# A change to a kernel

A Trainium2 kernel in Tile for eight cores. Each change is traced through the code before it is run; then its result is given, and at the end why.

## The inputs

From the reference program:

~~~python
D_MODEL = 2048
BATCH = 1
SEQ = 256
DEPTH = 1
CHUNK = 64
Q_BLOCK = 128
MIX_WIDTH = D_MODEL
EPS = 1e-6
MLA_HEADS = 8
MLA_Q_LORA = 512
MLA_KV_LORA = 256
MLA_NOPE = 128
MLA_ROPE = 64
MLA_V = 128
ROPE_BASE = 10000.0
SB_HEADS = 8
SB_DIM = 64
FOX_HEADS = 8
FOX_DIM = 64
IN_SIZES = (MLA_Q_LORA, MLA_KV_LORA, MLA_ROPE, 3 * SB_HEADS * SB_DIM, 3 * FOX_HEADS * FOX_DIM, FOX_HEADS)
IN_WIDTH = MLA_Q_LORA + MLA_KV_LORA + MLA_ROPE + 3 * SB_HEADS * SB_DIM + 3 * FOX_HEADS * FOX_DIM + FOX_HEADS
OUT_SIZES = (MLA_HEADS * MLA_V, SB_HEADS * SB_DIM, FOX_HEADS * FOX_DIM)
D_FF = 4 * D_MODEL
kernel_name = 'hybrid_mla_stickbreak_fox_block'
_drawn_inputs = setup_float32
def setup_float32(seed: int = 0) -> dict:
    key = jax.random.key(0)
    ks = jax.random.split(key, 20)
    n = jax.random.normal
    f32 = jnp.float32
    L, D = DEPTH, D_MODEL
    return {
        'x': n(ks[0], (BATCH, SEQ, D), f32),
        'c': n(ks[1], (BATCH, D), f32),
        'w_ada': n(ks[2], (L, D, 6 * D), f32) * (0.5 * D ** -0.5),
        'b_ada': n(ks[3], (L, 6 * D), f32) * 0.01,
        'norm_mix': 1.0 + 0.02 * n(ks[4], (L, D), f32),
        'w_in': n(ks[5], (L, D, IN_WIDTH), f32) * D ** -0.5,
        'q_norm': 1.0 + 0.02 * n(ks[6], (L, MLA_Q_LORA), f32),
        'w_uq': n(ks[7], (L, MLA_Q_LORA, MLA_HEADS * (MLA_NOPE + MLA_ROPE)), f32) * MLA_Q_LORA ** -0.5,
        'kv_norm': 1.0 + 0.02 * n(ks[8], (L, MLA_KV_LORA), f32),
        'w_ukv': n(ks[9], (L, MLA_KV_LORA, MLA_HEADS * (MLA_NOPE + MLA_V)), f32) * MLA_KV_LORA ** -0.5,
        'b_forget': 0.1 * n(ks[10], (L, FOX_HEADS), f32),
        'out_norm': 1.0 + 0.02 * n(ks[11], (L, MIX_WIDTH), f32),
        'w_out': n(ks[12], (L, MIX_WIDTH, D), f32) * MIX_WIDTH ** -0.5,
        'norm_ffn': 1.0 + 0.02 * n(ks[13], (L, D), f32),
        'w_ff1': n(ks[14], (L, D, D_FF), f32) * D ** -0.5,
        'w_ff2': n(ks[15], (L, D_FF, D), f32) * D_FF ** -0.5,
        'final_norm': 1.0 + 0.02 * n(ks[16], (D,), f32),
    }
def setup_float32(seed=0):
    import zlib
    import numpy as np
    out = dict(_drawn_inputs(seed))
    spreads = {}
    factors = {'b_ada': 2.997,
     'norm_mix': 8.0,
     'q_norm': 8.0,
     'kv_norm': 8.0,
     'b_forget': 8.0,
     'out_norm': 21.845,
     'norm_ffn': 16.76,
     'final_norm': 24.563}
    for name, (base, spread) in spreads.items():
        noise = np.random.default_rng([zlib.crc32(name.encode()), seed]).standard_normal(out[name].shape)
        drawn = base * np.exp(spread * noise) if base else spread * noise
        out[name] = __import__('jax').numpy.asarray(drawn.astype(out[name].dtype))
    for name, factor in factors.items():
        out[name] = (out[name] * factor).astype(out[name].dtype)
    return out
def setup_inputs():
    return {k: jnp.asarray(v).astype(jnp.bfloat16) for k, v in setup_float32(0).items()}
~~~

## The kernel

This version passes the check below. Parts that the changes do not touch are left out, as marked.

~~~python
from contextlib import ExitStack
import numpy as np
import concourse.bass as bass
import concourse.tile as tile
from concourse import mybir
CORES = ("core_a", "core_b", "hbm")
BF = mybir.dt.bfloat16
F16 = mybir.dt.float16
F32 = mybir.dt.float32
ACT = mybir.ActivationFunctionType
OP = mybir.AluOpType
AX = mybir.AxisListType
ET = mybir.EngineType
EPS = 1e-6
NEG = -1e30
def input_shard_spec():
    return {
        "w_uq": (None, None, CORES),
        "w_ukv": (None, None, CORES),
        "w_out": (None, None, CORES),
        "norm_mix": (None, CORES),
        "norm_ffn": (None, CORES),
        "w_ff1": (None, None, CORES),
        "w_ff2": (None, CORES, None),
        "final_norm": (CORES,),
        "b_forget": (None, CORES),
    }
def rope_table():
    pos = np.arange(256, dtype=np.float32)
    inv = np.float32(10000.0) ** (-np.arange(0, 64, 2, dtype=np.float32) / np.float32(64))
    ang = pos[:, None] * inv[None, :].astype(np.float32)
    c, s = np.cos(ang).T, np.sin(ang).T
    return np.concatenate([np.tile(c, (2, 1)), np.tile(s, (2, 1))], axis=1).astype(np.float32)
def gate_rows():
    m = np.zeros((8, 128), np.float16)
    m[np.arange(8), 120 + np.arange(8)] = 1.0
    return m
def kernel(tc: tile.TileContext, ins: dict, outs: list) -> None:
    nc = tc.nc
    out = outs[0]
    V, S, G, T = nc.vector, nc.scalar, nc.gpsimd, nc.tensor
    table = nc.inline_tensor(rope_table())
    gates = nc.inline_tensor(gate_rows())
    def mm(o, lhsT, rhs, start, stop):
        return T.matmul(o, lhsT, rhs, start=start, stop=stop, skip_group_check=True)
    with ExitStack() as late:
# ... lines 47 to 49 left out
        def sb(shape, dt, name):
            return sp.tile(shape, dt, name=name, tag=name)
        early = tc.sbuf_pool(name="early", bufs=1)
        ep = early.__enter__()
        def eb(shape, dt, name, tag=None, bufs=1):
            return ep.tile(shape, dt, name=name, tag=tag or name, bufs=bufs)
        def acc(name, shape=(128, 512), dt=F32):
            return pp.tile(list(shape), dt, name=name, tag="acc")
        def tmp(name, shape=(128, 512), dt=F32):
            return pp.tile(list(shape), dt, name=name, tag="tmp")
        S.preload_act_table_set("natural_log_exp_and_others")
        cb = sb([128, 16], BF, "cb")
        S.dma_start(out=cb[:], in_=ins["c"][0].rearrange("(p k) -> p k", k=16))
        vr = sb([14, 128], BF, "vr")
        S.dma_start(out=vr[0:2, :], in_=ins["norm_mix"][0].rearrange("(k p) -> k p", p=128))
        pid = nc.sync.partition_id()
        pid_v = nc.vector.partition_id()
        pid_g = nc.gpsimd.partition_id()
        chain = []
        def after(d, i):
            tc.add_manual_dep(d.ins, i.ins.name,
                              mybir.DependencyInfo(mybir.DependencyClass.Sync, mybir.DependencyReason.DATA),
                              reason="keeps the DMA queues free for an exchange")
        def ld(o, i, depth=4, hold=None):
            d = nc.sync.dma_start(out=o, in_=i)
            if len(chain) >= depth:
                after(d, chain[-depth])
            if hold is not None:
                after(d, hold)
            chain.append(d)
            return d
        xo = sb([128, 2, 256], BF, "xo")
        nc.sync.dma_start(out=xo[:], in_=ins["x"][0].rearrange("(t p) n -> p t n", p=128)[:, :, bass.ds(pid * 256, 256)])
        wada = ins["w_ada"][0].rearrange("(p k) n -> p k n", k=16)
        def ada_tile(blk):
            return eb([128, 16, 256], BF, f"wa{blk}", tag="wa", bufs=4)
        def ada_load(blk, k0=0, k1=16, step=4, **kw):
            for k in range(k0, k1, step):
                ld(wa[blk][:, k:k + step, :], wada[:, k:k + step, bass.ds(pid * 256 + blk * 2048, 256)], **kw)
        wa = {b: ada_tile(b) for b in (1, 0)}
        pid_s = nc.scalar.partition_id()
# ... lines 91 to 93 left out
        for k0, k1 in ((0, 8), (8, 13), (13, 16)):
# ... lines 95 to 101 left out
        wuq = sb([128, 4, 192], BF, "wuq")
        wukv = sb([128, 2, 256], BF, "wukv")
# ... lines 104 to 108 left out
        cs = sb([64, 512], F32, "cs")
        wo = sb([128, 16, 256], BF, "wo")
        w1 = sb([128, 8, 2, 1024], BF, "w1")
        w1src = ins["w_ff1"][0].rearrange("(r j p) n -> p r j n", p=128, j=2)
        w2a = sb([128, 8, 1024], BF, "w2a")
        w2src = ins["w_ff2"][0].rearrange("(k p) n -> p k n", p=128)
        def w2_load(dst, n):
            for k in (0, 2, 4, 6):
                ld(dst[:, k:k + 2, (n % 2) * 512:(n % 2) * 512 + 512], w2src[:, k:k + 2, n * 512:(n + 1) * 512])
        def w3_load(j, hold):
            for r0 in (0, 4):
                ld(w3[:, j, r0:r0 + 4, :], win[:, j, r0:r0 + 4, bass.ds(pid * 384 + 832, 384)], hold=hold)
                hold = None
        def loads_attention(hold):
            w3_load(1, hold)
            ld(wuq[:], ins["w_uq"][0].rearrange("(k p) n -> p k n", p=128))
            ld(wukv[:], ins["w_ukv"][0].rearrange("(k p) n -> p k n", p=128))
            nc.sync.dma_start(out=cs[:], in_=table[:, :])
            wa[2] = ada_tile(2)
            ada_load(2, 0, 8)
        def loads_rest(hold):
            ada_load(2, 8, 12, hold=hold)
            ada_load(2, 12, 16)
            wa[4] = ada_tile(4)
            ada_load(4)
            ld(wo[0:64, 8:16, :], ins["w_out"][0, 1024:1536, :].rearrange("(r p) n -> p r n", p=64))
            ld(wo[64:128, 8:16, :], ins["w_out"][0, 1536:2048, :].rearrange("(r p) n -> p r n", p=64))
            for r0 in (0, 4):
                ld(wo[:, r0:r0 + 4, :], ins["w_out"][0, r0 * 128:r0 * 128 + 512, :].rearrange("(r p) n -> p r n", p=128))
            wa[3] = ada_tile(3)
            ada_load(3)
        def loads_more(hold):
            for r in range(4):
                ld(w1[:, r, 0, :], w1src[:, r, 0, :], hold=hold)
                hold = None
        def loads_ffn(hold):
            for j in range(2):
                for r in range(4 - 4 * j, 8):
                    ld(w1[:, r, j, :], w1src[:, r, j, :], hold=hold)
                    hold = None
            w2_load(w2a, 0)
            w2_load(w2a, 1)
        def select(t, pat, base, mul, op, f):
            G.affine_select(out=t, in_=t, pattern=pat, compare_op=op, fill=f, base=base, channel_multiplier=mul)
        def const(shape, dt, name, fill, sel=()):
            t = sb(shape, dt, name)
            G.memset(t[:], fill)
            for a in sel:
                select(t[:], *a)
            return t
        a2s = sb([128, 8, 256], F16, "a2s")
        V.memset(a2s[:], 0.0)
        eps = sb([128, 1], F32, "eps")
# ... lines 162 to 164 left out
        ones = sb([128, 128], BF, "ones")
        V.memset(ones[:], 1.0)
        ident = const([128, 128], BF, "ident", 1.0, [([[-1, 128]], 0, 1, OP.is_equal, 0.0)])
# ... lines 168 to 171 left out
        pg = sb([128, 8, 256], F16, "pg")
# ... lines 173 to 176 left out
        ss_all = sb([8, 256], F32, "ss_all")
# ... lines 178 to 180 left out
        y_all = [t[:, :, 0:257] for t in yfin]
        fin = [t[:, :, 0:256] for t in yfin]
        shared = [ssx_all, *h_all, pg, ssp_all, a2r, ob_all, oa_all, ss_all, *rs_all, *ss3_all, *yfin]
        with tc.collective(replica_groups=[list(range(8))], sems=17, shared_outs=[t[:] for t in shared]) as cc:
            sems = list(cc.sems)
            def send(dst, src, repeat=None, rearrange=None):
                sem = sems.pop(0)
                inc = cc.remote_dma_broadcast_einops(dst, src, remote_sem=sem, repeat=repeat, rearrange=rearrange)
                cc.wait_inc(sem, inc, acquire=[dst])
            GATHER = "R p f -> S p R f"
            SCATTER = "R p S f -> S p R f"
# ... lines 192 to 203 left out
            nrev = const([128, 128], BF, "nrev", -1.0, [([[-1, 128]], 0, 1, OP.is_gt, 0.0)])
            ptri = sb([128, 256], F16, "ptri")
# ... lines 206 to 216 left out
            tsel = sb([8, 130], F32, "tsel")
# ... lines 218 to 221 left out
            keep3 = const([128, 384], BF, "keep3", 1.0)
            for lo in (0, 256):
                select(keep3[:, lo:lo + 128], [[1, 128]], 0, -1, OP.is_gt, 0.0)
# ... lines 225 to 232 left out
            def mod_steps(k0, k1):
                for k in range(k0, k1):
                    for j in range(4):
                        mm(mps[:, j:j + 1], wa[1 - j // 2][:, k, (j % 2) * 128:(j % 2) * 128 + 128], ca[:, k:k + 1],
                           k == 0 and j == 0, k == 15)
# ... lines 238 to 264 left out
            def bcol(b):
                return vc[:, 2 + b:14:6]
# ... lines 267 to 281 left out
            warm = tmp("warm")
# ... lines 283 to 298 left out
            KS = [(j, r) for j in range(2) for r in range(8)]
# ... lines 300 to 309 left out
            def p3_step(k, i):
                j, r = KS[k]
                mm(p3[i][:, 0:256], w3[:, j, r, i * 128:(i + 1) * 128], h_all[j][:, r, :], k == 0, k == 15)
# ... lines 313 to 324 left out
            wuqr = sb([128, 4, 64], BF, "wuqr")
            G.tensor_scalar(wuqr[:, :, 0:32], wuq[:, :, 160:192], -1.0, None, op0=OP.mult)
            G.tensor_copy(wuqr[:, :, 32:64], wuq[:, :, 128:160])
            def put(eng, pid_e, i, half):
                rows = slice(64 * half, 64 * half + 64)
                dst = a2s[rows, bass.ds((pid_e * 6 + 2 * i + half) & 7, 1), :]
                return (V.tensor_copy if eng is V else S.copy)(dst, p3[i][rows, 0:256].unsqueeze(1))
# ... lines 332 to 349 left out
            rkb = sb([128, 256], F32, "rkb")
            S.activation(rkb[:], st[:, 256:512], ACT.Ln, scale=4096.0 / 256, bias=eps[:])
            S.activation(rkb[:], rkb[:], ACT.Exp, scale=-0.5)
            rc = sb([128, 4], F32, "rc")
            S.activation(rc[:], st[:, 0:4], ACT.Ln, scale=4096.0 / 256, bias=eps[:])
            S.activation(rc[:], rc[:], ACT.Exp, scale=-0.5)
            fx = sb([128, 2], F32, "fx")
            V.tensor_scalar(fx[:], gt[:, 0:2], -64.0, nbf[:], op0=OP.mult, op1=OP.add)
            fa = sb([128, 2], F32, "fa")
# ... lines 359 to 361 left out
            vc2 = sb([128, 4], F32, "vc2")
            V.tensor_copy(vc2[:], vtp2[:, 0:4])
            r1 = tmp("r1", (64, 512))
            r2 = tmp("r2", (64, 512))
            kps = acc("kps")
            qps = acc("qps")
            vps = acc("vps")
            for k in range(4):
                mm(r1[:, 0:256], wuq[:, k, 128:192], pg[:, k, :], k == 0, k == 3)
            mm(r1[:, 256:512], ident[0:64, 0:64], pg[0:64, 6, :], False, True)
            for k in range(4):
                mm(r2[:, 0:256], wuqr[:, k, :], pg[:, k, :], k == 0, k == 3)
            mm(r2[:, 256:512], rot[:], pg[0:64, 6, :], False, True)
            for k in range(4):
                mm(qps[:, 0:256], wuq[:, k, 0:128], pg[:, k, :], k == 0, k == 3)
            for k in range(2):
                mm(kps[:, 0:256], wukv[:, k, 0:128], pg[:, 4 + k, :], k == 0, k == 1)
            ra = sb([64, 2, 256], F16, "ra")
            rb = sb([64, 2, 256], F16, "rb")
            rr = sb([64, 2, 256], F16, "rr")
            V.tensor_mul(ra[:], r1[:].rearrange("p (a n) -> p a n", a=2), cs[:, 0:256].unsqueeze(1).to_broadcast([64, 2, 256]))
            def got(t, p):
                e = ((p + 2) >> 3, (p >> 2) + 1, (((p + 6) >> 3) & 1) + 2)[t % 3]
                return a2r[:, bass.ds(e + 4 * (t // 3), 1), :].squeeze(1)
# ... lines 386 to 388 left out
            V.tensor_mul(rb[:], r2[:].rearrange("p (a n) -> p a n", a=2), cs[:, 256:512].unsqueeze(1).to_broadcast([64, 2, 256]))
            qnT = sb([128, 256], F16, "qnT")
            S.copy(qnT[:], qps[:, 0:256])
            V.tensor_scalar(k3[0][:], got(1, pid_v), 32.0, None, op0=OP.mult)
            V.tensor_scalar(q3[0][:], got(0, pid_v), 16.0, None, op0=OP.mult)
            V.tensor_add(rr[:], ra[:], rb[:])
            knT = sb([128, 256], F16, "knT")
            V.tensor_mul(knT[:], kps[:, 0:256], rkb[:])
            for i in range(2):
                G.tensor_copy(v3[i][:], got(3 * i + 2, pid_g))
            z = tmp("z")
            mm(z[:, 0:256], k3[0][:, 0:128], q3[0][:], True, False)
            mm(z[:, 256:384], k3[0][:, 128:256], q3[0][:, 128:256], False, False)
            ms_ = tmp("msc")
            for t, (lo, n) in enumerate(((0, 128), (128, 256))):
                qs = slice(t * 128, (t + 1) * 128)
                mm(ms_[:, lo + n - 128:lo + n], ident[:], mchunk[:], t == 0, False)
                mm(ms_[:, lo:lo + n], rr[:, 0, qs], rr[:, 1, 0:n], False, False)
                mm(ms_[:, lo:lo + n], qnT[:, qs], knT[:, 0:n], False, True)
            for t in range(2):
                for k in range(2):
                    mm(vps[:, t * 128:(t + 1) * 128], pg[:, 4 + k, t * 128:(t + 1) * 128], wukv[:, k, 128:256], k == 0 and t == 0, k == 1)
            qsc = sb([128, 2], F32, "qsc")
            V.tensor_scalar(qsc[:], rc[:, 0:4:2], float(4096 * 192.0 ** -0.5), None, op0=OP.mult)
            lf = sb([128, 2], F32, "lf")
            V.scalar_tensor_tensor(out=lf[:], in0=fx[:], scalar=0.0, in1=fa[:], op0=OP.max, op1=OP.add)
            V.tensor_scalar(k3[1][:], got(4, pid_v), 32.0, None, op0=OP.mult)
            lfh = sb([128, 2, 2], F16, "lfh")
            V.tensor_copy(lfh[:, 0, :], lf[:])
            V.tensor_scalar(q3[1][:], got(3, pid_v), 16.0, None, op0=OP.mult)
            V.tensor_sub(lfh[:, 1, :], lf[:], lfh[:, 0, :])
            fs = tmp("fs")
            mm(fs[:, 0:128], ident[:], mcaus[:], True, False)
            mm(fs[:, 256:384], ident[:], mcaus[:], False, False)
            for t, (lo, n) in enumerate(((0, 128), (128, 256))):
                mm(fs[:, lo:lo + n], q3[1][:, t * 128:(t + 1) * 128], k3[1][:, 0:n], False, False)
            for i in range(2):
                f0, f1 = (lfh[:, i, t:t + 1].to_broadcast([128, 128]) for t in range(2))
                mm(fs[:, 0:128], f0, ptri[:, 0:128], False, i == 1)
                mm(fs[:, 128:384], f0, ptri[:], False, False)
                mm(fs[:, 256:384], f1, ptri[:, 0:128], False, i == 1)
# ... lines 430 to 433 left out
            def sm_max(sc, scale, name):
                mx = sb([128, 2], F32, name + "mx")
                for t, (lo, n) in enumerate(((0, 128), (128, 256))):
                    V.reduce_max(mx[:, t:t + 1], sc[:, lo:lo + n], axis=AX.X)
                if scale is None:
                    V.tensor_scalar(mx[:], mx[:], -1.0, None, op0=OP.mult)
                else:
                    V.scalar_tensor_tensor(out=mx[:], in0=mx[:], scalar=-1.0, in1=scale[:], op0=OP.mult, op1=OP.mult)
                return mx
            def sm_exp(sc, mx, scale, name):
                sm = sb([128, 2], F32, name + "sm")
                pb = sb([128, 384], BF, name + "pb")
                for t, (lo, n) in enumerate(((0, 128), (128, 256))):
                    S.activation(pb[:, lo:lo + n], sc[:, lo:lo + n], ACT.Exp, bias=mx[:, t:t + 1],
                                 scale=1.0 if scale is None else scale[:, t:t + 1], accum_out=sm[:, t:t + 1])
                return pb, sm
            def sm_norm(pb, sm, name):
                rs = sb([128, 2], F32, name + "rs")
                V.reciprocal(rs[:], sm[:])
                for t, (lo, n) in enumerate(((0, 128), (128, 256))):
                    V.tensor_scalar(pb[:, lo:lo + n], pb[:, lo:lo + n], rs[:, t:t + 1], None, op0=OP.mult)
                pt = tmp(name + "pt", (128, 1024), BF)
                for i in range(3):
                    T.transpose(pt[:, i * 128:(i + 1) * 128], pb[:, i * 128:(i + 1) * 128], ident[:])
                pT = sb([128, 384], BF, name + "pT")
                V.tensor_copy(pT[:], pt[:, 0:384])
                return pT
            last_op = [None]
            def head_stat(o, onesm, name):
                so = sb([128, 256], BF, name + "so")
                S.square(so[:], o[:, 0:256])
                mm(o[:, 256:512], onesm[:], so[:], False, True)
            def head_norm(o, n, gcol, name):
                rn = sb([128, 256], F32, name + "rn")
                S.activation(rn[:], o[:, 256:512], ACT.Ln, scale=1.0 / n, bias=eps[:])
                S.activation(rn[:], rn[:], ACT.Exp, scale=-0.5)
                oT = sb([128, 256], BF, name + "oT")
                last_op[0] = V.scalar_tensor_tensor(out=oT[:], in0=o[:, 0:256], scalar=gcol, in1=rn[:], op0=OP.mult, op1=OP.mult)
                return oT
            ze = sb([128, 384], F32, "ze")
# ... lines 474 to 476 left out
            mmx = sm_max(ms_, qsc, "m")
            mpb, msum = sm_exp(ms_, mmx, qsc, "m")
            spf = sb([128, 384], F32, "spf")
            V.scalar_tensor_tensor(out=spf[:], in0=z[:, 0:384], scalar=0.0, in1=ze[:], op0=OP.max, op1=OP.add)
            spb = sb([128, 384], BF, "spb")
            G.tensor_mul(spb[:], spf[:], keep3[:])
            vm = sb([128, 2, 128], BF, "vm")
            vsc = sb([128, 4], F32, "vsc")
            V.tensor_scalar(vsc[:], rc[:], 64.0, None, op0=OP.mult)
            for t in range(2):
                S.mul(vm[:, t, :], vps[:, t * 128:(t + 1) * 128], vsc[:, 2 * t + 1:2 * t + 2])
            fmx = sm_max(fs, None, "f")
            mp2 = acc("mp2")
            def mod_cols(lo, w):
                for i in range(2):
                    for k in range(16):
                        mm(mp2[:, lo + i:lo + i + 1], w[:, k, i * 128:i * 128 + 128], ca[:, k:k + 1], lo + i + k == 0, k == 15)
            mod_cols(0, wa[2])
            for lo in (0, 256):
                mm(z[:, lo:lo + 128], ident[:], mstrict[:], False, False)
            mm(z[:, 0:384], nrev[:], spb[:], False, False)
            mm(z[:, 128:256], nones[:], spb[:, 256:384], False, True)
            fpb, fsum = sm_exp(fs, fmx, None, "f")
            for i in range(2):
                S.mul(vb[:, 2 * i:2 * i + 2, i * 64:i * 64 + 64], vtok[:, 2 * i:2 * i + 2, :], 64.0)
            mpT = sm_norm(mpb, msum, "m")
            V.tensor_sub(spf[:], z[:, 0:384], spf[:])
            ab = sb([128, 384], BF, "ab")
            S.activation(ab[:], spf[:], ACT.Exp)
            oa = acc("oa")
            mm(oa[:, 0:256], vm[:, 0, :], mpT[:, 0:256], True, False)
            mm(oa[:, 128:256], vm[:, 1, :], mpT[:, 256:384], False, True)
            head_stat(oa, ones, "m")
            fpT = sm_norm(fpb, fsum, "f")
            ob = acc("ob")
            mm(ob[:, 0:256], vb[:, 0, :], ab[:, 0:256], True, False)
            mm(ob[:, 128:256], vb[:, 1, :], ab[:, 256:384], False, False)
            mm(ob[:, 0:256], vb[:, 2, :], fpT[:, 0:256], False, False)
            mm(ob[:, 128:256], vb[:, 3, :], fpT[:, 256:384], False, True)
            oaT = head_norm(oa, 128, vc2[:, 0:1], "m")
            send(oa_all[:], oaT[:], repeat=GATHER)
            head_stat(ob, blk, "b")
            obT = head_norm(ob, 64, vc2[:, 1:2], "b")
            loads_more(last_op[0])
# ... lines 521 to 540 left out
            x2T = sb([128, 2, 256], F32, "x2T")
            sq2 = sb([128, 2, 256], BF, "sq2")
# ... lines 543 to 553 left out
            ssp = tmp("ssp")
            for j in range(2):
                mm(ssp[0:1, 0:256], ones[:, 0:1], sq2[:, j, :], j == 0, j == 1)
            ssr = sb([1, 256], F32, "ssr")
            V.tensor_copy(ssr[:], ssp[0:1, 0:256])
            send(ss_all[:], ssr[:], repeat="R p f -> S (R p) f")
            x2p = tmp("x2p")
            for t in range(2):
                for j in range(2):
                    T.transpose(x2p[:, t * 256 + j * 128:t * 256 + (j + 1) * 128], x2T[:, j, t * 128:(t + 1) * 128], identf[:])
# ... lines 564 to 566 left out
            def lb(shape, dt, name, off=None):
                if off is None:
                    off = cur[0]
                    cur[0] += (int(np.prod(shape[1:])) * (4 if dt == F32 else 2) + 63) // 64 * 64
                return lp.tile(shape, dt, name=name, tag=name, offset=off)
# ... lines 572 to 585 left out
            V.tensor_copy(x2[:], x2p[:].rearrange("p (t n) -> p t n", t=2))
            up = [(acc if f < 4 else tmp)(f"up{f}") for f in range(8)]
            for r in range(8):
                for f in range(8):
                    mm(up[f][:, 0:257], w1[:, r, 0, f * 128:(f + 1) * 128], y_all[0][:, r, :], r == 0, False)
            rfb = sb([128, 2, 128], F32, "rfb")
            for i in range(2):
                mm(up[6 + i][:, 257:385], ones8[:], ss_all[:, i * 128:(i + 1) * 128], False, True)
            for i in range(2):
                S.activation(rfb[:, i, :], up[6 + i][:, 257:385], ACT.Ln, scale=1.0 / 2048, bias=eps[:])
            S.activation(rfb[:], rfb[:], ACT.Exp, scale=-0.5)
            rfb = rfb[:].rearrange("p i n -> p (i n)")
            for f in range(8):
                for r in range(8):
                    mm(up[f][:, 0:257], w1[:, r, 1, f * 128:(f + 1) * 128], y_all[1][:, r, :], False, r == 7)
            bf = sb([128, 8], F32, "bf")
            uts = {}
            uts_ = [lb([128, 256], F32, f"ut{i}") for i in range(4)]
            for f in range(9):
                if f < 8:
                    ut = uts_[f % 2]
                    V.tensor_mul(ut[:], up[f][:, 0:256], rfb)
                    V.tensor_copy(bf[:, f:f + 1], up[f][:, 256:257])
                    ur = uts_[2 + f % 2]
                    S.activation(ur[:], ut[:], ACT.Relu, bias=bf[:, f:f + 1])
                    uts[f] = ur
                if f > 0:
                    V.tensor_mul(uT[:, f - 1, :], uts[f - 1][:], uts[f - 1][:])
            gmb = sb([128, 256], F32, "gmb")
            banks = [acc, tmp]
            def ff2_block(h, n, split=False):
                w, c = (w2a, w2b)[n // 2], (n % 2) * 512
                if not split:
                    fp = acc(f"fp{h}{n}")
                    for k in range(8):
                        mm(fp[:], uT[:, k, h * 128:(h + 1) * 128], w[:, k, c:c + 512], k == 0, k == 7)
                    src = fp[:].rearrange("p (s n) -> p s n", s=2)
                    V.tensor_copy(part[h][:, 2 * n:2 * n + 1, :], src[:, 0:1, :])
                    S.copy(part[h][:, 2 * n + 1:2 * n + 2, :], src[:, 1:2, :])
                    return
                for i in range(2):
                    fp = banks[i](f"fp{h}{n}{i}")
                    for k in range(8):
                        mm(fp[:, 0:256], uT[:, k, h * 128:(h + 1) * 128], w[:, k, c + i * 256:c + i * 256 + 256], k == 0, k == 7)
                    if i:
                        V.tensor_copy(part[h][:, 2 * n + i, :], fp[:, 0:256])
                    else:
                        S.copy(part[h][:, 2 * n + i, :], fp[:, 0:256])
# ... lines 634 to 662 left out
            def s3_of(h):
                s3 = sb([128, 1], F32, f"s3{h}")
                V.reduce_sum(s3[:], ss3_all[h][:], axis=AX.XY)
                S.activation(s3[:], s3[:], ACT.Ln, scale=1.0 / 2048, bias=eps[:])
                S.activation(s3[:], s3[:], ACT.Exp, scale=-0.5)
                return s3
# ... lines 669 to 678 left out
~~~

## The check

Each version is built for the chip and then run in the instruction-level simulator with its race detector on. The run must end, and the outputs must be finite and agree with the reference within bounds. A version can fail by a data race, a semaphore race, a deadlock, NaN or inf, wrong values, a read of memory that it has not written, or a refusal by the build. The simulator fills memory that was never written with NaN and refuses most reads of bytes that still belong to an earlier tile. Tile gives a tile its slot at its first write; tiles of one tag take their slots in the order in which the code first writes them, while other ready work may be reordered; a deadlock over slots is found when the kernel is built. The race detector takes semaphore waits and drains, with what follows from them, as order. Queue order serves between TensorE's matmuls and transposes, except in the row-tile case below; on another engine it does not order a compute instruction's write after an earlier compute instruction's read, whatever the distance. It also counts as data races, when nothing orders them, two engines on one PSUM bank and 32-partition quadrant, reads included; two matmuls from different row tiles of one tiling mode into one bank and quadrant; and two Pool instructions in which different Q7 cores both read or both write the same 16 partitions, the cores being counted from each operand's start partition. A wait on an engine's compute instruction covers its earlier compute instructions. Most reads of SBUF or PSUM bytes last written under another tensor's name are refused, padding included.

## Change 1, to the kernel above

~~~diff
--- before.py
+++ after.py
@@ -61,7 +61,6 @@
         cb = sb([128, 16], BF, "cb")
         S.dma_start(out=cb[:], in_=ins["c"][0].rearrange("(p k) -> p k", k=16))
         vr = sb([14, 128], BF, "vr")
-        S.dma_start(out=vr[0:2, :], in_=ins["norm_mix"][0].rearrange("(k p) -> k p", p=128))
         pid = nc.sync.partition_id()
         pid_v = nc.vector.partition_id()
         pid_g = nc.gpsimd.partition_id()
@@ -91,6 +90,7 @@
         bada = ins["b_ada"][0].rearrange("(b n) -> b n", b=6)
         for j in range(2):
             S.dma_start(out=vr[2 + 6 * j:8 + 6 * j, :], in_=bada[:, bass.ds(pid_s * 256 + j * 128, 128)])
+        S.dma_start(out=vr[0:2, :], in_=ins["norm_mix"][0].rearrange("(k p) -> k p", p=128))
         for k0, k1 in ((0, 8), (8, 13), (13, 16)):
             for b in (1, 0):
                 ada_load(b, k0, k1, k1 - k0, depth=99)
@@ -120,32 +120,33 @@
                 ld(w3[:, j, r0:r0 + 4, :], win[:, j, r0:r0 + 4, bass.ds(pid * 384 + 832, 384)], hold=hold)
                 hold = None
         def loads_attention(hold):
-            w3_load(1, hold)
-            ld(wuq[:], ins["w_uq"][0].rearrange("(k p) n -> p k n", p=128))
+            ld(wuq[:], ins["w_uq"][0].rearrange("(k p) n -> p k n", p=128), hold=hold)
             ld(wukv[:], ins["w_ukv"][0].rearrange("(k p) n -> p k n", p=128))
             nc.sync.dma_start(out=cs[:], in_=table[:, :])
             wa[2] = ada_tile(2)
             ada_load(2, 0, 8)
+        def wo_load(b, hold=None):
+            if b:
+                ld(wo[0:64, 8:16, :], ins["w_out"][0, 1024:1536, :].rearrange("(r p) n -> p r n", p=64), hold=hold)
+                ld(wo[64:128, 8:16, :], ins["w_out"][0, 1536:2048, :].rearrange("(r p) n -> p r n", p=64))
+                return
+            for r0 in (0, 4):
+                ld(wo[:, r0:r0 + 4, :], ins["w_out"][0, r0 * 128:r0 * 128 + 512, :].rearrange("(r p) n -> p r n", p=128))
         def loads_rest(hold):
             ada_load(2, 8, 12, hold=hold)
             ada_load(2, 12, 16)
+            wo_load(0)
             wa[4] = ada_tile(4)
             ada_load(4)
-            ld(wo[0:64, 8:16, :], ins["w_out"][0, 1024:1536, :].rearrange("(r p) n -> p r n", p=64))
-            ld(wo[64:128, 8:16, :], ins["w_out"][0, 1536:2048, :].rearrange("(r p) n -> p r n", p=64))
-            for r0 in (0, 4):
-                ld(wo[:, r0:r0 + 4, :], ins["w_out"][0, r0 * 128:r0 * 128 + 512, :].rearrange("(r p) n -> p r n", p=128))
+            wo_load(1)
             wa[3] = ada_tile(3)
-            ada_load(3)
-        def loads_more(hold):
-            for r in range(4):
-                ld(w1[:, r, 0, :], w1src[:, r, 0, :], hold=hold)
+        def w1_load(j, rs, hold=None):
+            for r in rs:
+                ld(w1[:, r, j, :], w1src[:, r, j, :], hold=hold)
                 hold = None
         def loads_ffn(hold):
-            for j in range(2):
-                for r in range(4 - 4 * j, 8):
-                    ld(w1[:, r, j, :], w1src[:, r, j, :], hold=hold)
-                    hold = None
+            w1_load(0, range(2, 8), hold)
+            w1_load(1, range(8))
             w2_load(w2a, 0)
             w2_load(w2a, 1)
         def select(t, pat, base, mul, op, f):
@@ -201,7 +202,7 @@
             mchunk = const([128, 128], BF, "mchunk", 0.0)
             G.memset(mchunk[0:64, 64:128], NEG)
             mstrict = const([128, 128], BF, "mstrict", 0.0, [([[1, 128]], 0, -1, OP.is_gt, NEG)])
-            nrev = const([128, 128], BF, "nrev", -1.0, [([[-1, 128]], 0, 1, OP.is_gt, 0.0)])
+            nrev = const([128, 128], BF, "nrev", -1.0, [([[-1, 128]], 0, 1, OP.is_ge, 0.0)])
             ptri = sb([128, 256], F16, "ptri")
             G.memset(ptri[:], 1.0)
             select(ptri[:, 0:128], [[1, 128]], 0, -1, OP.is_ge, 0.0)
@@ -214,14 +215,15 @@
             G.memset(blk[0:64, 0:64], 1.0)
             G.memset(blk[64:128, 64:128], 1.0)
             ones8 = const([8, 128], F32, "ones8", 1.0)
+            fones = const([128, 128], BF, "fones", 1.0)
+            G.memset(fones[:, 0:64], 0.0)
+            epsb = const([128, 1], F32, "epsb", EPS)
+            G.memset(epsb[64:128, :], 0.0)
             tsel = sb([8, 130], F32, "tsel")
             G.memset(tsel[:], 0.0)
             G.memset(tsel[0:4, 0:1], 0.5)
             G.memset(tsel[0:6, 1:130], 1.0)
             G.memset(tsel[0:4, 1:130], 0.0)
-            keep3 = const([128, 384], BF, "keep3", 1.0)
-            for lo in (0, 256):
-                select(keep3[:, lo:lo + 128], [[1, 128]], 0, -1, OP.is_gt, 0.0)
             vb = const([128, 4, 128], BF, "vb", 0.0)
             ce = sb([128, 16], F32, "ce")
             S.activation(ce[:], cb[:], ACT.Exp, scale=-1.0)
@@ -279,6 +281,7 @@
                 last = V.tensor_scalar(ho[:], xsT[:, j, :], modc[:, j:j + 1], modc[:, 2 + j:3 + j], op0=OP.mult, op1=OP.add)
                 send(h_all[j][:], ho[:], repeat=GATHER)
             w3_load(0, last)
+            w3_load(1, None)
             warm = tmp("warm")
             for i in range(15):
                 mm(warm[:, 0:256], ident16[:], a2s[:, 0, :], i == 0, i == 14)
@@ -347,6 +350,24 @@
                 mm(gt[:, t:t + 1], pg[:, 7, t * 128:(t + 1) * 128], gsel[:], t == 0, True)
             vtp2 = tmp("vtp2", (128, 1024), BF)
             T.transpose(vtp2[:, 0:4], vr2[:], ident[0:4, 0:4])
+            r1 = tmp("r1", (64, 512))
+            r2 = tmp("r2", (64, 512))
+            kps = acc("kps")
+            qps = acc("qps")
+            vps = acc("vps")
+            for k in range(4):
+                mm(r1[:, 0:256], wuq[:, k, 128:192], pg[:, k, :], k == 0, k == 3)
+            mm(r1[:, 256:512], ident[0:64, 0:64], pg[0:64, 6, :], False, True)
+            for k in range(2):
+                mm(kps[:, 0:256], wukv[:, k, 0:128], pg[:, 4 + k, :], k == 0, k == 1)
+            for k in range(4):
+                mm(qps[:, 0:256], wuq[:, k, 0:128], pg[:, k, :], k == 0, k == 3)
+            for k in range(4):
+                mm(r2[:, 0:256], wuqr[:, k, :], pg[:, k, :], k == 0, k == 3)
+            mm(r2[:, 256:512], rot[:], pg[0:64, 6, :], False, True)
+            for t in range(2):
+                for k in range(2):
+                    mm(vps[:, t * 128:(t + 1) * 128], pg[:, 4 + k, t * 128:(t + 1) * 128], wukv[:, k, 128:256], k == 0 and t == 0, k == 1)
             rkb = sb([128, 256], F32, "rkb")
             S.activation(rkb[:], st[:, 256:512], ACT.Ln, scale=4096.0 / 256, bias=eps[:])
             S.activation(rkb[:], rkb[:], ACT.Exp, scale=-0.5)
@@ -355,85 +376,74 @@
             S.activation(rc[:], rc[:], ACT.Exp, scale=-0.5)
             fx = sb([128, 2], F32, "fx")
             V.tensor_scalar(fx[:], gt[:, 0:2], -64.0, nbf[:], op0=OP.mult, op1=OP.add)
+            ra = sb([64, 2, 256], F16, "ra")
+            rb = sb([64, 2, 256], F16, "rb")
+            rr = sb([64, 2, 256], F16, "rr")
+            V.tensor_mul(ra[:], r1[:].rearrange("p (a n) -> p a n", a=2), cs[:, 0:256].unsqueeze(1).to_broadcast([64, 2, 256]))
+            knT = sb([128, 256], F16, "knT")
+            V.tensor_mul(knT[:], kps[:, 0:256], rkb[:])
+            qnT = sb([128, 256], F16, "qnT")
+            S.copy(qnT[:], qps[:, 0:256])
             fa = sb([128, 2], F32, "fa")
             S.activation(fa[:], fx[:], ACT.Abs)
             S.activation(fa[:], fa[:], ACT.Exp, scale=-1.0)
             S.activation(fa[:], fa[:], ACT.Ln, bias=one1[:])
-            vc2 = sb([128, 4], F32, "vc2")
-            V.tensor_copy(vc2[:], vtp2[:, 0:4])
-            r1 = tmp("r1", (64, 512))
-            r2 = tmp("r2", (64, 512))
-            kps = acc("kps")
-            qps = acc("qps")
-            vps = acc("vps")
-            for k in range(4):
-                mm(r1[:, 0:256], wuq[:, k, 128:192], pg[:, k, :], k == 0, k == 3)
-            mm(r1[:, 256:512], ident[0:64, 0:64], pg[0:64, 6, :], False, True)
-            for k in range(4):
-                mm(r2[:, 0:256], wuqr[:, k, :], pg[:, k, :], k == 0, k == 3)
-            mm(r2[:, 256:512], rot[:], pg[0:64, 6, :], False, True)
-            for k in range(4):
-                mm(qps[:, 0:256], wuq[:, k, 0:128], pg[:, k, :], k == 0, k == 3)
-            for k in range(2):
-                mm(kps[:, 0:256], wukv[:, k, 0:128], pg[:, 4 + k, :], k == 0, k == 1)
-            ra = sb([64, 2, 256], F16, "ra")
-            rb = sb([64, 2, 256], F16, "rb")
-            rr = sb([64, 2, 256], F16, "rr")
-            V.tensor_mul(ra[:], r1[:].rearrange("p (a n) -> p a n", a=2), cs[:, 0:256].unsqueeze(1).to_broadcast([64, 2, 256]))
+            V.tensor_mul(rb[:], r2[:].rearrange("p (a n) -> p a n", a=2), cs[:, 256:512].unsqueeze(1).to_broadcast([64, 2, 256]))
+            V.tensor_add(rr[:], ra[:], rb[:])
             def got(t, p):
                 e = ((p + 2) >> 3, (p >> 2) + 1, (((p + 6) >> 3) & 1) + 2)[t % 3]
                 return a2r[:, bass.ds(e + 4 * (t // 3), 1), :].squeeze(1)
             q3 = [sb([128, 256], F16, f"q3{i}") for i in range(2)]
             k3 = [sb([128, 256], F16, f"k3{i}") for i in range(2)]
             v3 = [sb([128, 256], F16, f"v3{i}") for i in range(2)]
-            V.tensor_mul(rb[:], r2[:].rearrange("p (a n) -> p a n", a=2), cs[:, 256:512].unsqueeze(1).to_broadcast([64, 2, 256]))
-            qnT = sb([128, 256], F16, "qnT")
-            S.copy(qnT[:], qps[:, 0:256])
+            lf = sb([128, 2], F32, "lf")
+            V.scalar_tensor_tensor(out=lf[:], in0=fx[:], scalar=0.0, in1=fa[:], op0=OP.max, op1=OP.add)
+            lfh = sb([128, 2, 2], F16, "lfh")
+            V.tensor_copy(lfh[:, 0, :], lf[:])
+            V.tensor_sub(lfh[:, 1, :], lf[:], lfh[:, 0, :])
+            qsc = sb([128, 2], F32, "qsc")
+            V.tensor_scalar(qsc[:], rc[:, 0:4:2], float(4096 * 192.0 ** -0.5), None, op0=OP.mult)
+            vsc = sb([128, 4], F32, "vsc")
+            V.tensor_scalar(vsc[:], rc[:], 64.0, None, op0=OP.mult)
+            vc2 = sb([128, 4], F32, "vc2")
+            V.tensor_copy(vc2[:], vtp2[:, 0:4])
+            vm = sb([128, 2, 128], BF, "vm")
+            for t in range(2):
+                S.mul(vm[:, t, :], vps[:, t * 128:(t + 1) * 128], vsc[:, 2 * t + 1:2 * t + 2])
             V.tensor_scalar(k3[0][:], got(1, pid_v), 32.0, None, op0=OP.mult)
             V.tensor_scalar(q3[0][:], got(0, pid_v), 16.0, None, op0=OP.mult)
-            V.tensor_add(rr[:], ra[:], rb[:])
-            knT = sb([128, 256], F16, "knT")
-            V.tensor_mul(knT[:], kps[:, 0:256], rkb[:])
+            S.mul(k3[1][:], got(4, pid_s), 32.0)
+            S.mul(q3[1][:], got(3, pid_s), 16.0)
             for i in range(2):
                 G.tensor_copy(v3[i][:], got(3 * i + 2, pid_g))
+            TILES = ((0, 128), (128, 256))
+            ms_ = tmp("msc")
+            fs = tmp("fs")
             z = tmp("z")
-            mm(z[:, 0:256], k3[0][:, 0:128], q3[0][:], True, False)
+            for t, (lo, n) in enumerate(TILES):
+                mm(ms_[:, lo + n - 128:lo + n], ident[:], mchunk[:], t == 0, False)
+                mm(fs[:, lo + n - 128:lo + n], ident[:], mcaus[:], t == 0, False)
+                mm(z[:, 256 * t:256 * t + 128], ident[:], mstrict[:], t == 0, False)
+            for t, (lo, n) in enumerate(TILES):
+                qs = slice(t * 128, (t + 1) * 128)
+                mm(ms_[:, lo:lo + n], qnT[:, qs], knT[:, 0:n], False, False)
+                mm(ms_[:, lo:lo + n], rr[:, 0, qs], rr[:, 1, 0:n], False, True)
+            for i in range(2):
+                f0, f1 = (lfh[:, i, t:t + 1].to_broadcast([128, 128]) for t in range(2))
+                mm(fs[:, 0:128], f0, ptri[:, 0:128], False, False)
+                mm(fs[:, 128:384], f0, ptri[:], False, False)
+                mm(fs[:, 256:384], f1, ptri[:, 0:128], False, False)
+            mm(z[:, 0:256], k3[0][:, 0:128], q3[0][:], False, False)
             mm(z[:, 256:384], k3[0][:, 128:256], q3[0][:, 128:256], False, False)
-            ms_ = tmp("msc")
-            for t, (lo, n) in enumerate(((0, 128), (128, 256))):
-                qs = slice(t * 128, (t + 1) * 128)
-                mm(ms_[:, lo + n - 128:lo + n], ident[:], mchunk[:], t == 0, False)
-                mm(ms_[:, lo:lo + n], rr[:, 0, qs], rr[:, 1, 0:n], False, False)
-                mm(ms_[:, lo:lo + n], qnT[:, qs], knT[:, 0:n], False, True)
-            for t in range(2):
-                for k in range(2):
-                    mm(vps[:, t * 128:(t + 1) * 128], pg[:, 4 + k, t * 128:(t + 1) * 128], wukv[:, k, 128:256], k == 0 and t == 0, k == 1)
-            qsc = sb([128, 2], F32, "qsc")
-            V.tensor_scalar(qsc[:], rc[:, 0:4:2], float(4096 * 192.0 ** -0.5), None, op0=OP.mult)
-            lf = sb([128, 2], F32, "lf")
-            V.scalar_tensor_tensor(out=lf[:], in0=fx[:], scalar=0.0, in1=fa[:], op0=OP.max, op1=OP.add)
-            V.tensor_scalar(k3[1][:], got(4, pid_v), 32.0, None, op0=OP.mult)
-            lfh = sb([128, 2, 2], F16, "lfh")
-            V.tensor_copy(lfh[:, 0, :], lf[:])
-            V.tensor_scalar(q3[1][:], got(3, pid_v), 16.0, None, op0=OP.mult)
-            V.tensor_sub(lfh[:, 1, :], lf[:], lfh[:, 0, :])
-            fs = tmp("fs")
-            mm(fs[:, 0:128], ident[:], mcaus[:], True, False)
-            mm(fs[:, 256:384], ident[:], mcaus[:], False, False)
-            for t, (lo, n) in enumerate(((0, 128), (128, 256))):
-                mm(fs[:, lo:lo + n], q3[1][:, t * 128:(t + 1) * 128], k3[1][:, 0:n], False, False)
-            for i in range(2):
-                f0, f1 = (lfh[:, i, t:t + 1].to_broadcast([128, 128]) for t in range(2))
-                mm(fs[:, 0:128], f0, ptri[:, 0:128], False, i == 1)
-                mm(fs[:, 128:384], f0, ptri[:], False, False)
-                mm(fs[:, 256:384], f1, ptri[:, 0:128], False, i == 1)
+            for t, (lo, n) in enumerate(TILES):
+                mm(fs[:, lo:lo + n], q3[1][:, t * 128:(t + 1) * 128], k3[1][:, 0:n], False, True)
             vtok = acc("vtok", (128, 8, 64))
             for i in range(2):
                 for t in range(2):
                     mm(vtok[:, 2 * i + t, :], v3[i][:, t * 128:(t + 1) * 128], fold[:], i + t == 0, True)
             def sm_max(sc, scale, name):
                 mx = sb([128, 2], F32, name + "mx")
-                for t, (lo, n) in enumerate(((0, 128), (128, 256))):
+                for t, (lo, n) in enumerate(TILES):
                     V.reduce_max(mx[:, t:t + 1], sc[:, lo:lo + n], axis=AX.X)
                 if scale is None:
                     V.tensor_scalar(mx[:], mx[:], -1.0, None, op0=OP.mult)
@@ -441,17 +451,12 @@
                     V.scalar_tensor_tensor(out=mx[:], in0=mx[:], scalar=-1.0, in1=scale[:], op0=OP.mult, op1=OP.mult)
                 return mx
             def sm_exp(sc, mx, scale, name):
-                sm = sb([128, 2], F32, name + "sm")
                 pb = sb([128, 384], BF, name + "pb")
-                for t, (lo, n) in enumerate(((0, 128), (128, 256))):
+                for t, (lo, n) in enumerate(TILES):
                     S.activation(pb[:, lo:lo + n], sc[:, lo:lo + n], ACT.Exp, bias=mx[:, t:t + 1],
-                                 scale=1.0 if scale is None else scale[:, t:t + 1], accum_out=sm[:, t:t + 1])
-                return pb, sm
-            def sm_norm(pb, sm, name):
-                rs = sb([128, 2], F32, name + "rs")
-                V.reciprocal(rs[:], sm[:])
-                for t, (lo, n) in enumerate(((0, 128), (128, 256))):
-                    V.tensor_scalar(pb[:, lo:lo + n], pb[:, lo:lo + n], rs[:, t:t + 1], None, op0=OP.mult)
+                                 scale=1.0 if scale is None else scale[:, t:t + 1])
+                return pb
+            def sm_t(pb, name):
                 pt = tmp(name + "pt", (128, 1024), BF)
                 for i in range(3):
                     T.transpose(pt[:, i * 128:(i + 1) * 128], pb[:, i * 128:(i + 1) * 128], ident[:])
@@ -459,65 +464,62 @@
                 V.tensor_copy(pT[:], pt[:, 0:384])
                 return pT
             last_op = [None]
-            def head_stat(o, onesm, name):
+            def weigh(o, v, w, first, final):
+                mm(o[:, 0:256], v(0), w[:, 0:256], first, False)
+                mm(o[:, 128:256], v(1), w[:, 256:384], False, final)
+            def head_stat(o, l, onesm, name):
                 so = sb([128, 256], BF, name + "so")
                 S.square(so[:], o[:, 0:256])
+                l2 = sb([128, 256], BF, name + "l2")
+                V.scalar_tensor_tensor(out=l2[:], in0=l, scalar=EPS, in1=l, op0=OP.mult, op1=OP.mult)
+                mm(o[:, 256:512], onesm[:], l2[:], False, False)
                 mm(o[:, 256:512], onesm[:], so[:], False, True)
-            def head_norm(o, n, gcol, name):
+            def head_norm(o, n, gcol, name, **kw):
                 rn = sb([128, 256], F32, name + "rn")
-                S.activation(rn[:], o[:, 256:512], ACT.Ln, scale=1.0 / n, bias=eps[:])
+                S.activation(rn[:], o[:, 256:512], ACT.Ln, scale=1.0 / n, **kw)
                 S.activation(rn[:], rn[:], ACT.Exp, scale=-0.5)
                 oT = sb([128, 256], BF, name + "oT")
                 last_op[0] = V.scalar_tensor_tensor(out=oT[:], in0=o[:, 0:256], scalar=gcol, in1=rn[:], op0=OP.mult, op1=OP.mult)
                 return oT
+            mmx = sm_max(ms_, qsc, "m")
+            mpb = sm_exp(ms_, mmx, qsc, "m")
             ze = sb([128, 384], F32, "ze")
             S.activation(ze[:], z[:, 0:384], ACT.Abs)
             S.activation(ze[:], ze[:], ACT.Exp, scale=-1.0)
             S.activation(ze[:], ze[:], ACT.Ln, bias=one1[:])
-            mmx = sm_max(ms_, qsc, "m")
-            mpb, msum = sm_exp(ms_, mmx, qsc, "m")
-            spf = sb([128, 384], F32, "spf")
-            V.scalar_tensor_tensor(out=spf[:], in0=z[:, 0:384], scalar=0.0, in1=ze[:], op0=OP.max, op1=OP.add)
-            spb = sb([128, 384], BF, "spb")
-            G.tensor_mul(spb[:], spf[:], keep3[:])
-            vm = sb([128, 2, 128], BF, "vm")
-            vsc = sb([128, 4], F32, "vsc")
-            V.tensor_scalar(vsc[:], rc[:], 64.0, None, op0=OP.mult)
-            for t in range(2):
-                S.mul(vm[:, t, :], vps[:, t * 128:(t + 1) * 128], vsc[:, 2 * t + 1:2 * t + 2])
             fmx = sm_max(fs, None, "f")
+            fpb = sm_exp(fs, fmx, None, "f")
             mp2 = acc("mp2")
             def mod_cols(lo, w):
                 for i in range(2):
                     for k in range(16):
                         mm(mp2[:, lo + i:lo + i + 1], w[:, k, i * 128:i * 128 + 128], ca[:, k:k + 1], lo + i + k == 0, k == 15)
+            mpT = sm_t(mpb, "m")
+            for i in range(2):
+                V.tensor_scalar(vb[:, 2 * i:2 * i + 2, i * 64:i * 64 + 64], vtok[:, 2 * i:2 * i + 2, :], 64.0, None, op0=OP.mult)
+            spb = sb([128, 384], BF, "spb")
+            V.scalar_tensor_tensor(out=spb[:], in0=z[:, 0:384], scalar=0.0, in1=ze[:], op0=OP.max, op1=OP.add)
+            oa = acc("oa")
+            ob = acc("ob")
+            sums = acc("sums")
+            weigh(oa, lambda t: vm[:, t, :], mpT, True, True)
+            weigh(sums[:, 0:256], lambda t: ones[:], mpT, True, True)
             mod_cols(0, wa[2])
-            for lo in (0, 256):
-                mm(z[:, lo:lo + 128], ident[:], mstrict[:], False, False)
             mm(z[:, 0:384], nrev[:], spb[:], False, False)
             mm(z[:, 128:256], nones[:], spb[:, 256:384], False, True)
-            fpb, fsum = sm_exp(fs, fmx, None, "f")
-            for i in range(2):
-                S.mul(vb[:, 2 * i:2 * i + 2, i * 64:i * 64 + 64], vtok[:, 2 * i:2 * i + 2, :], 64.0)
-            mpT = sm_norm(mpb, msum, "m")
-            V.tensor_sub(spf[:], z[:, 0:384], spf[:])
             ab = sb([128, 384], BF, "ab")
-            S.activation(ab[:], spf[:], ACT.Exp)
-            oa = acc("oa")
-            mm(oa[:, 0:256], vm[:, 0, :], mpT[:, 0:256], True, False)
-            mm(oa[:, 128:256], vm[:, 1, :], mpT[:, 256:384], False, True)
-            head_stat(oa, ones, "m")
-            fpT = sm_norm(fpb, fsum, "f")
-            ob = acc("ob")
-            mm(ob[:, 0:256], vb[:, 0, :], ab[:, 0:256], True, False)
-            mm(ob[:, 128:256], vb[:, 1, :], ab[:, 256:384], False, False)
-            mm(ob[:, 0:256], vb[:, 2, :], fpT[:, 0:256], False, False)
-            mm(ob[:, 128:256], vb[:, 3, :], fpT[:, 256:384], False, True)
+            S.activation(ab[:], z[:, 0:384], ACT.Exp)
+            fpT = sm_t(fpb, "f")
+            weigh(ob, lambda t: vb[:, 2 + t, :], fpT, True, False)
+            weigh(sums[:, 256:512], lambda t: fones[:], fpT, False, True)
+            weigh(ob, lambda t: vb[:, t, :], ab, False, True)
+            head_stat(oa, sums[:, 0:256], ones, "m")
             oaT = head_norm(oa, 128, vc2[:, 0:1], "m")
             send(oa_all[:], oaT[:], repeat=GATHER)
-            head_stat(ob, blk, "b")
-            obT = head_norm(ob, 64, vc2[:, 1:2], "b")
-            loads_more(last_op[0])
+            head_stat(ob, sums[:, 256:512], blk, "b")
+            obT = head_norm(ob, 64, vc2[:, 1:2], "b", bias=epsb[:])
+            ada_load(3, hold=last_op[0])
+            w1_load(0, range(2))
             send(ob_all[:], obT[:], repeat=GATHER)
             mod_cols(2, wa[4])
             ga = sb([128, 2], F32, "ga")
@@ -551,16 +553,6 @@
                 V.scalar_tensor_tensor(out=x2T[:, j, :], in0=xp[j][:, 0:256], scalar=ga[:, j:j + 1], in1=xoT[:, j, :],
                                        op0=OP.mult, op1=OP.add)
                 S.square(sq2[:, j, :], x2T[:, j, :])
-            ssp = tmp("ssp")
-            for j in range(2):
-                mm(ssp[0:1, 0:256], ones[:, 0:1], sq2[:, j, :], j == 0, j == 1)
-            ssr = sb([1, 256], F32, "ssr")
-            V.tensor_copy(ssr[:], ssp[0:1, 0:256])
-            send(ss_all[:], ssr[:], repeat="R p f -> S (R p) f")
-            x2p = tmp("x2p")
-            for t in range(2):
-                for j in range(2):
-                    T.transpose(x2p[:, t * 256 + j * 128:t * 256 + (j + 1) * 128], x2T[:, j, t * 128:(t + 1) * 128], identf[:])
             early.__exit__(None, None, None)
             lp = late.enter_context(tc.sbuf_pool(name="late", bufs=1, reuse_waits="tile"))
             cur = [16448 + 8192]
@@ -583,34 +575,48 @@
             uT = lb([128, 8, 256], BF, "uT")
             x2 = lb([128, 2, 256], F32, "x2")
             part = [lb([128, 8, 256], BF, f"part{h}") for h in range(2)]
-            V.tensor_copy(x2[:], x2p[:].rearrange("p (t n) -> p t n", t=2))
             up = [(acc if f < 4 else tmp)(f"up{f}") for f in range(8)]
-            for r in range(8):
-                for f in range(8):
-                    mm(up[f][:, 0:257], w1[:, r, 0, f * 128:(f + 1) * 128], y_all[0][:, r, :], r == 0, False)
+            def ff1(j, rs, fs_):
+                for r in rs:
+                    for f in fs_:
+                        mm(up[f][:, 0:257], w1[:, r, j, f * 128:(f + 1) * 128], y_all[j][:, r, :], j + r == 0, (j, r) == (1, 7))
+            F = range(8)
+            ff1(0, range(3), F)
+            ssr = sb([1, 256], F32, "ssr")
+            for t in range(2):
+                cols = slice(t * 128, (t + 1) * 128)
+                for j in range(2):
+                    mm(up[6 + t][0:1, 257:385], ones[:, 0:1], sq2[:, j, cols], False, j == 1)
+                V.tensor_copy(ssr[:, cols], up[6 + t][0:1, 257:385])
+            send(ss_all[:], ssr[:], repeat="R p f -> S (R p) f")
+            for t in range(2):
+                for j in range(2):
+                    u = up[2 * t + j][:, 257:385]
+                    mm(u, x2T[:, j, t * 128:(t + 1) * 128], identf[:], False, True)
+                    V.tensor_copy(x2[:, t, j * 128:(j + 1) * 128], u)
+            ff1(0, range(3, 8), F)
             rfb = sb([128, 2, 128], F32, "rfb")
             for i in range(2):
-                mm(up[6 + i][:, 257:385], ones8[:], ss_all[:, i * 128:(i + 1) * 128], False, True)
-            for i in range(2):
-                S.activation(rfb[:, i, :], up[6 + i][:, 257:385], ACT.Ln, scale=1.0 / 2048, bias=eps[:])
+                mm(up[4 + i][:, 257:385], ones8[:], ss_all[:, i * 128:(i + 1) * 128], False, True)
+            for i in range(2):
+                S.activation(rfb[:, i, :], up[4 + i][:, 257:385], ACT.Ln, scale=1.0 / 2048, bias=eps[:])
             S.activation(rfb[:], rfb[:], ACT.Exp, scale=-0.5)
             rfb = rfb[:].rearrange("p i n -> p (i n)")
-            for f in range(8):
-                for r in range(8):
-                    mm(up[f][:, 0:257], w1[:, r, 1, f * 128:(f + 1) * 128], y_all[1][:, r, :], False, r == 7)
+            ff1(1, range(4), F)
             bf = sb([128, 8], F32, "bf")
             uts = {}
-            uts_ = [lb([128, 256], F32, f"ut{i}") for i in range(4)]
+            uts_ = [lb([128, 256], F32, f"ut{i}") for i in range(6)]
             for f in range(9):
                 if f < 8:
-                    ut = uts_[f % 2]
+                    ff1(1, range(4, 8), [f])
+                    ut = uts_[f % 3]
                     V.tensor_mul(ut[:], up[f][:, 0:256], rfb)
                     V.tensor_copy(bf[:, f:f + 1], up[f][:, 256:257])
-                    ur = uts_[2 + f % 2]
+                    ur = uts_[3 + f % 3]
                     S.activation(ur[:], ut[:], ACT.Relu, bias=bf[:, f:f + 1])
                     uts[f] = ur
                 if f > 0:
-                    V.tensor_mul(uT[:, f - 1, :], uts[f - 1][:], uts[f - 1][:])
+                    (V if f % 2 == 0 else G).tensor_mul(uT[:, f - 1, :], uts[f - 1][:], uts[f - 1][:])
             gmb = sb([128, 256], F32, "gmb")
             banks = [acc, tmp]
             def ff2_block(h, n, split=False):
~~~

### Trace

1. The diff, hunk by hunk.
 - The `norm_mix` DMA into `vr[0:2]` moves behind the `b_ada` ones.
 - Loads are split anew: `wo_load`, `w1_load`, `ada_load(3)` after `last_op`, `w3_load(1, None)` earlier.
 - `nrev` uses `is_ge`. `fones` and `epsb` are new, `keep3` goes.
 - `r1`, `r2` (tmp) and `kps`, `qps`, `vps` (acc) are written before the reads of `st`, `gt`, `vtp2`.
 - Vector and Scalar work is reordered; `k3[1]`, `q3[1]` go to Scalar with `pid_s`.
 - Masks open the groups of `ms_`, `fs`, `z`.
 - Softmax is left unnormalised. `sums` (acc) holds the row sums, and `head_stat` adds EPS·l².
 - `ssp` and `x2p` go; their sums and transposes use columns 257:385 of the `up` banks.
 - ff1 is cut into pieces, `uts_` has six tiles, and Pool takes half of the squares.

2. Loads: is a slice lost? `w1_load(0, range(2))` gives r=0,1. `loads_ffn` gives j=0 r=2..7 and j=1 r=0..7, sixteen in all. `wo` still gets rows 0..3, 4..7 and both halves of 8..15. `wa[3]` is assigned in `loads_rest`, while `ada_load(3, hold=last_op[0])` now follows `obT`. It is the fifth tile of tag `wa` (order 1, 0, 2, 4, 3), so it takes the slot of `wa[1]`, whose readers are the early `mod_steps`. The hold is a Vector instruction that needs no `wa[3]`. No cycle shows. `vr[0:2]` is still written before the left-out reader.

3. Tag order in PSUM. `up` uses four acc and four tmp at once, so there are at least four of each. Can `r2` wait for a slot whose reader waits for `r2`? The readers of `st`, `gt`, `vtp2` (`rkb`, `rc`, `fx`, `vc2`) use only those tiles, constants and `nbf`, on Scalar and Vector. In data they need no later matmul, and with four tmp slots `st`, `vtp2`, `r1` and `r2` all fit at once. `ms_`, `fs`, `z` follow `r1`, `r2`, which are freed by `ra` and `rb`; those need `cs` alone besides. `mpt` and `fpt` then wait for tiles read by `vc2` and `mpb`, independent too. For acc, first writes go `kps`, `qps`, `vps`, `vtok`, `oa`, `sums`, `mp2`, `ob`. The last four wait for `knT`, `qnT`, `vm` and the `vb` copies. None of these needs one of the last four tiles, so this closes.

4. Written bits in the score banks. `ms_`: t=0 with start writes 0:128 and clears the bank; t=1 writes 256:384 where bits are clear. The `qnT` product for t=1 covers 128:384: it overwrites 128:256 and adds on 256:384. `fs`: `ptri` adds on 0:128, overwrites 128:256, adds on 256:384; the q·k products then add. `z`: masks at 0:128 and 256:384, then `k3·q3` adds on 0:128, overwrites 128:256, and adds on 256:384. All agree with the Trainium skill's PSUM page: a matmul without `first_mm` overwrites where the bit is clear.

5. Does dropping `keep3` break softplus? A masked `z` is about -1e30: Abs gives 1e30, Exp(-1e30)=0, Ln(1)=0, max(z,0)=0, so `spb` is 0. Finite. `nrev` with `is_ge` is -1 for i≥j, so the diagonal now supplies the -softplus(z) that `V.tensor_sub` supplied. It is rounded to bf16. With z near 100 the step is 0.5, so one weight may err by a factor near e^0.25. When one key dominates, the per-head norm cancels that factor; mixtures with a small z in front are few. A loss of precision, apparently small in the whole output.

6. Row sums. `weigh(sums[:, 0:256], ones, mpT, True, True)` clears the bank; the fox call has first=False on 256:512, clear bits, and overwrites, then adds on the last 128. `fones` columns 0:64 are zero, so partitions 0:64 of the fox sum are 0. There `epsb` is EPS; at 64:128 it is 0 and EPS·l² stands in. 64·EPS·l²·(1/64) matches the norm of o/l. For `oa`, `ones` sums 128 partitions and the scale is 1/128. `head_norm` for "m" has no bias, and its input is positive.

7. Operand legality of `V.scalar_tensor_tensor(out=l2[:], in0=l, ..., in1=l, ...)`. `l` is a slice of `sums`, so both tensor inputs lie in PSUM. The Trainium skill's PSUM page says VectorE takes at most one: the second is read as zeros and no error is reported. Consequence if zeros: `l2`=0 and the EPS term is gone. Partitions 0:64 of the fox part had 0 anyway and keep `epsb`. For MLA and fox, EPS=1e-6 is beside a mean square of v enlarged by a norm weight near 8 or an input norm near 8, so the change is far below bf16. Ln sees no zero there. Values survive either way; a refusal at build is possible, but no printed line shows one.

8. `epsb[64:128]` is a Pool memset from partition 64 after a full memset. By the core count from the start partition, different Q7 cores write 64:128. Is it ordered? Tile records the write-after-write on one tile and produces the needed waits; `blk[64:128, 64:128]` is the same kind of write nearby. `fones[:, 0:64]` starts at partition 0, same cores.

9. `up` banks. `ff1(0, range(3), F)` gives start at r=0 for every bank, clearing 257:385. The stat sums write partition 0 of `up[6]`, `up[7]`: the first overwrites, j=1 adds. That sets bits for the whole quadrant there, but `rfb` now uses `up[4]`, `up[5]`, untouched in those columns. The identity products use `up[0]`..`up[3]`, each once. So no stale addition. Vector reads against later ff1 writes in one bank are dependencies that Tile serialises. `ssr` has both halves before the send; `x2` gets all four blocks.

10. ff1 pieces: j=0 r 0..2, 3..7; j=1 r 0..3, then 4..7 per f, with stop at (1,7). `uts_`: f=0 uses 0 and 3, f=1 uses 1 and 4, f=3 reuses 0 and 3, whose reader (the f=1 square, on Pool) is tracked. f=8 is even, so Vector squares tile 7. Pool operands are all SBUF.

11. `S.mul(k3[1][:], got(4, pid_s), 32.0)` uses Scalar's own register, as its engine needs. Pool space grows by two 1 KiB tiles in `lb`; the total cannot be formed from the printed lines.

12. Forecast: ordering, bits and slots close. The riskiest new access is `in0=l, in1=l` in PSUM; it costs only an EPS term as step 7 shows, with a build refusal as the remaining danger. A pass is the likelier outcome.

Verdict before the run: it passes the check (chance of passing: 62 in 100).

### Result

The version was refused by the build.

~~~text
AssertionError: scalar_tensor_tensor: in0 and in1 cannot both be in PSUM; an instruction reads at most one non-scalar input from PSUM (copy one to SBUF first)
~~~

## Trying a fix

Step 7 found it: `l` is a slice of `sums`, so the `in0` and `in1` of the refused `scalar_tensor_tensor` in `head_stat` both lie in PSUM. A repair must form EPS·l² with one PSUM tensor input; both calls share this line.

~~~diff
--- before.py
+++ after.py
@@ -472,5 +472,5 @@
                 S.square(so[:], o[:, 0:256])
                 l2 = sb([128, 256], BF, name + "l2")
-                V.scalar_tensor_tensor(out=l2[:], in0=l, scalar=EPS, in1=l, op0=OP.mult, op1=OP.mult)
+                S.activation(l2[:], l, ACT.Square, scale=EPS ** 0.5)
                 mm(o[:, 256:512], onesm[:], l2[:], False, False)
                 mm(o[:, 256:512], onesm[:], so[:], False, True)
~~~

The Scalar activation reads `l` once and squares sqrt(EPS)·l, which is EPS·l², so no instruction has two PSUM tensor inputs. The EPS term is kept, and no tile or slot is added. Square already runs through `S.square`. What the refusal may have hidden: the space for six `uts_` tiles in the late pool, a race in the reordered parts, and the bf16 rounding of the diagonal softplus. These weigh moderately against a pass. Chance of passing: 77 in 100.

The patched version passed the check.

The run confirms that the build accepts `head_stat` with one PSUM tensor input and that the check passes; it was not run on a chip. The patch cures the fault for the check and keeps the EPS term. It gives up only the placement of this square on Vector. Copying `l` to SBUF first would also do. The six `uts_` tiles, the reordering and the bf16 diagonal passed together with it, and no run tested them alone.

## Why change 1 failed

The deciding rule is that an instruction reads at most one non-scalar input from PSUM. The Trainium skill's PSUM page states the same limit for a VectorE instruction. Naming one slice twice still makes two tensor inputs. Before the change, `head_stat` held only `S.square` and one matmul, and EPS entered as the bias of the `Ln` activation, so no tensor product was needed there.

On a chip. The build refuses this version, so no program exists and nothing reaches a chip.

The trace in hindsight. Step 7 held the cause and dismissed it. It cited the limit of one PSUM tensor input, and then asked only what zeros would do to the values. It closed with "a refusal at build is possible, but no printed line shows one". The check counts a refusal by the build as a failure, so a broken operand rule had to be weighed as a refusal before any question of values. That the rule was broken could be seen before the run; that the build refuses it, where the page describes a silent read of zeros, was learned from the message.

Step 12 repeated the mistake: it named a build refusal as the remaining danger, and still took the line to cost only an EPS term and forecast a pass.

Step 10 gives `uts_` tile 0 the wrong reader: the f=1 square on Pool reads tile 3, while tile 0 is read by the f=0 Relu on ScalarE; its conclusion is not affected. The trace named no second fault, and the patched version showed none.

To carry over. When a change adds a two-tensor VectorE instruction, find the memory of each input through the helper's arguments. If both lie in PSUM, even as the same slice, forecast a build refusal without weighing the values.
